# A change to a kernel

A Trainium2 kernel in raw Bass. Each change is traced through the code before it is run; then its result is given, and at the end why.

## The inputs

From the reference program:

~~~python
D_MODEL = 1024
BATCH = 1
SEQ = 512
DEPTH = 1
MIX_WIDTH = D_MODEL
ATTN_WIDTH = D_MODEL // 2
GDN_WIDTH = MIX_WIDTH - ATTN_WIDTH
DIFF_HEAD_DIM = 128
DIFF_QK_DIM = DIFF_HEAD_DIM // 2
DIFF_HEADS = ATTN_WIDTH // DIFF_HEAD_DIM
ATTN_BLOCK = 128
GDN_HEAD_DIM = 128
GDN_HEADS = GDN_WIDTH // GDN_HEAD_DIM
CONV_WIDTH = 4
GDN_CHUNK = 64
IN_COLS = 3 * ATTN_WIDTH + 4 * GDN_WIDTH + 2 * GDN_HEADS
N_KEYS = 128
N_EXPERTS = N_KEYS * N_KEYS
PEER_HEADS = 8
PEER_TOPK = 16
PEER_KEY_DIM = 256
PEER_HALF = PEER_KEY_DIM // 2
PEER_BLOCK = 128
MOD_CHUNKS = 6
NORM_EPS = 1e-6
NEG_INF = -1e30
kernel_name = "hymba_diffattn_gdn_peer_layer"
_drawn_inputs = setup_inputs
def setup_inputs(seed: int = 0) -> dict:
    key = jax.random.key(seed)
    ks = jax.random.split(key, 24)
    D = D_MODEL
    def nrm(k, shape, scale):
        return jax.random.normal(k, shape, jnp.float32) * scale
    dt = jnp.exp(jax.random.uniform(ks[10], (DEPTH, GDN_HEADS), jnp.float32,
                                    minval=math.log(1e-3), maxval=math.log(1e-1)))
    return {
        "x": nrm(ks[0], (BATCH, SEQ, D), 1.0),
        "c": nrm(ks[1], (BATCH, D), 1.0),
        "w_mod": nrm(ks[2], (DEPTH, D, MOD_CHUNKS * D), 0.5 * D ** -0.5),
        "b_mod": nrm(ks[3], (DEPTH, MOD_CHUNKS * D), 0.01),
        "pre_mix_gain": 1.0 + nrm(ks[4], (DEPTH, D), 0.02),
        "post_mix_gain": 1.0 + nrm(ks[5], (DEPTH, D), 0.02),
        "pre_ffn_gain": 1.0 + nrm(ks[6], (DEPTH, D), 0.02),
        "post_ffn_gain": 1.0 + nrm(ks[7], (DEPTH, D), 0.02),
        "w_in": nrm(ks[8], (DEPTH, D, IN_COLS), D ** -0.5),
        "conv_w": nrm(ks[9], (DEPTH, CONV_WIDTH, 3 * GDN_WIDTH), CONV_WIDTH ** -0.5),
        "a_log": jnp.log(jax.random.uniform(ks[11], (DEPTH, GDN_HEADS), jnp.float32,
                                             minval=1.0, maxval=16.0)),
        "dt_bias": dt + jnp.log(-jnp.expm1(-dt)),
        "lambda_q1": nrm(ks[12], (DEPTH, DIFF_QK_DIM), 0.1),
        "lambda_k1": nrm(ks[13], (DEPTH, DIFF_QK_DIM), 0.1),
        "lambda_q2": nrm(ks[14], (DEPTH, DIFF_QK_DIM), 0.1),
        "lambda_k2": nrm(ks[15], (DEPTH, DIFF_QK_DIM), 0.1),
        "attn_norm_gain": 1.0 + nrm(ks[16], (DEPTH, DIFF_HEAD_DIM), 0.02),
        "gdn_norm_gain": 1.0 + nrm(ks[17], (DEPTH, GDN_HEAD_DIM), 0.02),
        "w_out": nrm(ks[18], (DEPTH, MIX_WIDTH, D), MIX_WIDTH ** -0.5),
        "w_query": nrm(ks[19], (DEPTH, D, PEER_HEADS * PEER_KEY_DIM), D ** -0.5),
        "sub_keys": nrm(ks[20], (DEPTH, PEER_HEADS, 2, N_KEYS, PEER_HALF), PEER_HALF ** -0.5),
        "expert_down": nrm(ks[21], (DEPTH, N_EXPERTS, D), D ** -0.5),
        "expert_up": nrm(ks[22], (DEPTH, N_EXPERTS, D), D ** -0.5),
    }
def setup_inputs(seed=0):
    import zlib
    import numpy as np
    out = dict(_drawn_inputs(seed))
    spreads = {}
    factors = {'post_ffn_gain': 8.0, 'lambda_q2': 4.591, 'gdn_norm_gain': 3.018}
    for name, (base, spread) in spreads.items():
        noise = np.random.default_rng([zlib.crc32(name.encode()), seed]).standard_normal(out[name].shape)
        drawn = base * np.exp(spread * noise) if base else spread * noise
        out[name] = __import__('jax').numpy.asarray(drawn.astype(out[name].dtype))
    for name, factor in factors.items():
        out[name] = (out[name] * factor).astype(out[name].dtype)
    return out
~~~

## The kernel

This version passes the check below. Parts that the changes do not touch are left out, as marked.

~~~python
import math
from contextlib import ExitStack
import concourse.bass as bass
from concourse import mybir
F32 = mybir.dt.float32
F32R = mybir.dt.float32r
BF16 = mybir.dt.bfloat16
I32 = mybir.dt.int32
U32 = mybir.dt.uint32
ALU = mybir.AluOpType
ACT = mybir.ActivationFunctionType
AX_X = mybir.AxisListType.X
P = 128
D = 1024
SEQ = 512
KD = D // P
NB = SEQ // P
H = 4
HD = 128
QK = 64
CH = 128
NCH = SEQ // CH
CJ = 64
EPS = 1e-6
NEG = -1e30
LOWEST = -3.4e38
LAMBDA_INIT = 0.8 - 0.6 * math.exp(0.0)
PH = 8
TOPK = 16
N_TILES = 128
T_VA, T_Z, T_KQ, T_GDN, T_OUT, T_QUERY = 0, 4, 8, 16, 28, 36
SLOT0 = T_KQ + 2
N_MOD = 48
T_DOWN = 52
T_UP = T_DOWN + N_TILES
T_ALL = T_UP + N_TILES
RAW = 4
SPLIT = 2
AHEAD = RAW + 2
WSLOT = 4
BEST = [9 + 24 * b for b in range(NB)]
NG = NB - 1
TD = NG * P
ROWS = 8
PICKS = PH * TOPK
APICK = 8
MGROUP = 32
DOWN_BANK = (6, 7, 4, 5)
GATE_TILE = 116
# ... lines 50 to 55 stand in the diff
def mod_order(m):
    half, r = divmod(m, 24)
    return (3 * half + r % 2, r // 2) if r < 16 else (3 * half + 2, r - 16)
def build(nc, x, c, mod_tiles, mod_bias_col, gain_cols, in_tiles,
          ba_w, conv_col, a_log, dt_bias, lambdas, head_gain_cols, out_tiles, query_tiles, keys_t,
          expert_tiles, out):
    act_dram = nc.dram_tensor("act_scratch", (N_TILES, P, SEQ), F32).ap()
    gate_flat = nc.dram_tensor("gate_scratch", (CELLS + NG * P * PICKS,), F32).ap()
    gate_dram = gate_flat[0:CELLS].rearrange("(n p t) -> n p t", n=N_TILES, p=P)
    x1_dram = nc.dram_tensor("x1_scratch", (NB, P, D), F32).ap()
    with ExitStack() as ctx:
        def sem(name):
            return ctx.enter_context(nc.semaphore(name))
        cursor = [17408]
        def at(name, shape, dt, offset=None):
            size = 2 if dt == BF16 else 4
            for n in shape[1:]:
                size *= n
            offset = cursor[0] if offset is None else offset
            cursor[0] = offset + (size + 31) // 32 * 32
            assert cursor[0] <= 229344, (name, cursor[0])
            return nc.alloc_sbuf_tensor_at(name, shape, dt, offset=offset)
        ident = at("ident", [P, P], F32)
        acol = at("acol", [P, 2, KD], F32)
        bcol = at("bcol", [P, 2, KD], F32)
        gaincol = at("gaincol", [P, 4, KD], F32)
        modbcol = at("modbcol", [P, 6, KD], F32)
        small = at("small", [P, 64], F32)
        iota16 = at("iota16", [P, TOPK], BF16)
        iotaN = at("iotaN", [P, P], F32)
        gate_m_at = cursor[0]
        gate_m = at("gate_m", [P, D], F32)
        gate_f = at("gate_f", [P, D], F32)
        raw = at("raw", [P, RAW, D], F32)
        whi = at("whi", [P, SPLIT, D], F32R)
        wlo = at("wlo", [P, SPLIT, D], F32R)
        acts = cursor[0]
        act_hi = at("act_hi", [P, KD, SEQ], F32R)
        act_lo = at("act_lo", [P, KD, SEQ], F32R)
        phase = cursor[0]
        xn = at("xn", [P, NB, D], F32)
        kbeg = at("kbeg", [P, NB, 512], F32, phase)
        kdec = at("kdec", [P, NB, 512], F32)
        modx = at("modx", [P, 4, D], F32, phase)
        l2r = at("l2r", [P, 8, SEQ], F32, phase)
        modr = at("modr", [P, 8, D], F32)
        cursor[0] -= 4 * D * 4
        onat = at("onat", [P, NB, D], F32, cursor[0] - 4 * D * 4)
        xs2 = at("xs2", [P, NB, D], F32, cursor[0] - 4 * D * 4)
        kq = cursor[0]
        kaT = at("kaT", [P, H, SEQ], F32)
        qaT = at("qaT", [P, H, SEQ], F32)
        osq = at("osq", [P, NB * D], F32, kq)
        va_at = cursor[0]
        va = at("va", [P, NB, 512], F32)
        zs = at("zs", [P, NB, 512], F32)
        k_at = cursor[0] + 4 * SEQ * 4
        qkvT = at("qkvT", [P, 12, SEQ], F32)
        u = at("u", [P, NB, 512], F32, cursor[0] - 4 * SEQ * 4)
        t_base = cursor[0]
        Tm = at("Tm", [P, NB, 512], F32)
        TT = at("TT", [P, NB, 512], F32)
        PM = at("PM", [P, NB, 512], F32)
        after_t = cursor[0]
        bias = at("bias", [P, 2, 512], F32, t_base)
        pr = at("pr", [P, 2, 2, 512], F32)
        pT = at("pT", [P, 2, 512], F32)
        rel = at("rel", [P, 512], F32)
        negm = at("negm", [P, 512], F32)
        wk = at("wk", [P, 4, 512], F32, t_base + 2 * 512 * 4)
        vbeta = at("vbeta", [P, NB, 512], F32, after_t)
        c_row = at("c_row", [P, D], F32, after_t + D * 4)
        masks = at("masks", [P, 10, P], F32)
        state = at("state", [P, 512], F32)
        vnew = at("vnew", [P, 512], F32)
        ones = at("ones", [P, P], F32, cursor[0] - 512 * 4)
        mrow = at("mrow", [P, 576], F32, cursor[0] + 3 * P * 4)
        gsm = at("gsm", [P, 288], F32)
        baw = at("baw", [P, KD, 8], F32)
        modcol = at("modcol", [P, 6, KD], F32)
# ... lines 136 to 193 left out
        aout = at("aout", [P, 2, SEQ], F32)
# ... lines 195 to 334 left out
        s_act = sem("gelu_done")
        s_ast = [sem(f"act_stored{i}") for i in range(2)]
# ... lines 337 to 370 left out
        def _(sp):
            dq = sp.dma_start
            dq(c_row[:], c.partition_broadcast(P)).then_inc(s_crow, 16)
            for b in range(NB):
                dq(xn[:, b, :], x[b]).then_inc(s_x, 16)
            for dst, src in [(gaincol[:], gain_cols), (modbcol[:], mod_bias_col), (baw[:], ba_w)]:
                dq(dst, src).then_inc(s_c, 16)
            def load_mod(m):
                if m == 16:
                    sp.wait_ge(s_xT, KD)
                if 8 <= m < 16:
                    sp.wait_ge(s_modu, m - 7)
                if 20 <= m < 24:
                    sp.wait_ge(s_modu, m - 3)
                if m == 24:
                    sp.wait_ge(s_av, H * NB)
                if 26 <= m < 40:
                    sp.wait_ge(s_uw, NB)
                if 32 <= m < 40:
                    sp.wait_ge(s_modu, m - 7)
                dst, landed, _ = mod_slot(m)
                dq(dst, mod_tiles[m]).then_inc(landed, 16)
            def load_raw(n, src):
                if n >= RAW:
                    sp.wait_ge(s_lo, n - RAW + 1)
                dq(raw[:, n % RAW, :], src).then_inc(s_raw[n % RAW], 16)
            for m in range(16):
                load_mod(m)
                if m % 4 == 3:
                    for n in (m // 2 - 1, m // 2):
                        load_raw(n, in_tiles[4 * (n % 2) + n // 2])
            for dst, src in [(mrow[:, 0:48], conv_col),
                             (hgain, head_gain_cols),
                             (alog4, a_log.partition_broadcast(P)),
                             (dt4, dt_bias.partition_broadcast(P)),
                             (lam_in, lambdas.partition_broadcast(P))]:
                dq(dst, src).then_inc(s_hc, 16)
            for n in range(T_KQ, T_OUT):
                for m in range(2 * n, min(2 * n + 2, 24)):
                    load_mod(m)
                load_raw(n, in_tiles[n])
            for n in range(4):
                load_raw(T_OUT + n, out_tiles[n])
            gate_cells = gate_flat[0:CELLS].rearrange("(p q) -> p q", p=P)
            sp.wait_ge(s_zm, 1)
            for q in range(TD * P // (NB * SEQ)):
                dq(gate_cells[:, q * NB * SEQ:(q + 1) * NB * SEQ], zeros[:]).then_inc(s_zst, 16)
            for m in range(24, 32):
                load_mod(m)
            for n in range(4, 8):
                load_raw(T_OUT + n, out_tiles[n])
                for m in range(2 * n + 24, 2 * n + 26):
                    load_mod(m)
            sp.wait_ge(s_on, NB)
            for b in range(NB):
                dq(xn[:, b, :], x[b]).then_inc(s_xr, 16)
            for n in range(4):
                load_raw(T_QUERY + n, query_tiles[n])
            for b in range(NB):
                sp.wait_ge(s_x1[b], 1)
                dq(x1_dram[b], xn[:, b, :]).then_inc(s_x1o, 16)
            sp.wait_ge(s_hlo, 2 * KD)
            sp.wait_ge(s_x1o, 16 * NB)
            dq(keys[:], keys_t).then_inc(s_key, 16)
            for n in range(4, 16):
                load_raw(T_QUERY + n, query_tiles[n])
            for n in range(AHEAD):
                load_raw(T_DOWN + n, expert_tiles[n])
            def down_tiles(t0, count):
                with sp.Fori(0, count // 4) as i:
                    for j in range(4):
                        t = i * 4 + (t0 + j)
                        sp.wait_ge(s_act, t + 1)
                        dq(act_dram[t], aout[:, j % 2, :]).then_inc(s_ast[j % 2], 16)
                        sp.wait_ge(s_lo, t + (T_DOWN + AHEAD - RAW + 1))
                        slot = (T_DOWN + AHEAD + j) % RAW
                        dq(raw[:, slot, :], expert_tiles[t + AHEAD]).then_inc(s_raw[slot], 16)
            def gates_in(t, j):
                dq(a_in[:, j, :], act_dram[t, :, 0:TD]).then_inc(s_ain[j], 16)
                dq(g_in[:, j, :], gate_dram[t]).then_inc(s_gin[j], 16)
            down_tiles(0, 8)
            for m in range(40, N_MOD):
# ... lines 453 to 467 stand in the diff
                    sp.wait_ge(s_lo, t + (T_UP + AHEAD - RAW + 1))
                    dq(raw[:, slot, :], expert_tiles[t + (N_TILES + AHEAD)]).then_inc(s_raw[slot], 16)
                if gates_more:
                    sp.wait_ge(s_cf, t + RAW)
                    gates_in(t + 2 * RAW - 1, (j + RAW - 1) % RAW)
            for r in range(RAW - 1):
                sp.wait_ge(s_cf, r + 1)
                gates_in(r + RAW, r)
            with sp.Fori(0, N_TILES // 4 - 2) as i:
                for j in range(4):
                    up_tile(i * 4 + j, j, True, True)
            for b in range(NB):
                dq(x1[:, b, :], x1_dram[b]).then_inc(s_x1l, 16)
            for t in range(N_TILES - 8, N_TILES):
                up_tile(t, t % 4, t + AHEAD < N_TILES, t + 2 * RAW - 1 < N_TILES)
            for b in FINISH:
                for half in range(2):
                    if b == FINISH[-1] or half == 0:
                        sp.wait_ge(s_yo[b], half + 1)
                    if b == FINISH[-1]:
                        w = slice(half * 512, (half + 1) * 512)
                        dq(out[b][:, w], yo[:, b, w]).then_inc(s_out, 16)
                    elif half == 0:
                        dq(out[b], yo[:, b, :]).then_inc(s_out, 16)
            sp.wait_ge(s_out, 16 * (NB + 1))
        @block.gpsimd
        def _(pool):
            g = nc.gpsimd
            g.memset(ident[:], 0.0)
            g.memset(ones[:], 1.0)
            g.memset(small[:, 0:1], EPS)
            g.iota(xij[:, 0, :], pattern=[[0, P]], base=0, channel_multiplier=1)
            g.iota(xij[:, 1, :], pattern=[[1, P]], base=0, channel_multiplier=0)
            g.iota(rel[:], pattern=[[-1, 512]], base=384, channel_multiplier=1,
                   allow_small_or_imprecise_dtypes=True)
            g.iota(iota16[:], pattern=[[1, TOPK]], base=0, channel_multiplier=0,
                   allow_small_or_imprecise_dtypes=True)
            g.iota(iotaN[:], pattern=[[1, P]], base=0, channel_multiplier=0,
                   allow_small_or_imprecise_dtypes=True)
            g.iota(tokcol, pattern=[[P, NB]], base=0, channel_multiplier=1,
                   allow_small_or_imprecise_dtypes=True)
            g.drain()
            g.affine_select(out=ident[:], in_=ident[:], compare_op=ALU.not_equal, fill=1.0, base=0,
                            pattern=[[-1, P]], channel_multiplier=1).then_inc(s_pool, 1)
            def lo(n, j):
                pool.wait_ge(s_hi, n + 1)
                g.tensor_tensor(wlo[:, j % SPLIT, :], raw[:, j % RAW, :],
                                whi[:, j % SPLIT, :].bitcast(F32), ALU.subtract).then_inc(s_lo, 1)
            def lows(t0, t1):
                with pool.Fori(0, (t1 - t0) // RAW) as i:
                    for j in range(RAW):
                        lo(i * RAW + (t0 + j), t0 + j)
            def by_head(ap):
                return ap.rearrange("p (h n) -> p h n", h=H)
            pool.wait_ge(s_lo, T_KQ)
            lows(T_KQ, T_OUT)
            pool.wait_ge(s_sc, H * NB)
            g.memset(zeros[:], 0.0).then_inc(s_zm, 1)
            pool.wait_ge(s_kg, 2 * NB)
            for t in range(NB):
                q = qkvT[:, 0:H, t * P:(t + 1) * P]
                last = g.tensor_tensor(q, q, by_head(egT[:, t, :]), ALU.mult)
            last.then_inc(s_qg, 1)
            pool.wait_ge(s_uw, NB)
            for c in range(NCH - 1):
                pool.wait_ge(s_st, c + 1)
                g.tensor_tensor(by_head(carried), by_head(state[:]),
                                g_last[:, 4 * c:4 * c + 4].unsqueeze(2).to_broadcast([P, H, P]),
                                ALU.mult).then_inc(s_car, 1)
                if c == 1:
                    pool.wait_ge(s_ams, 2)
                for b in {1: (0,), 2: (1, 2, 3)}.get(c, ()):
                    o = by_head(onat[:, b, 0:512])
                    g.tensor_tensor(o, o, o_ms[:, 8 * b:8 * b + 4].unsqueeze(2).to_broadcast([P, H, P]),
                                    ALU.mult).then_inc(s_ona, 1)
            lows(T_OUT, T_QUERY)
            pool.wait_ge(s_xr, 16 * NB)
            for b in (0, 2):
                pool.wait_ge(s_yg, b // 2 + 1)
                g.tensor_tensor(xn[:, b, :], xn[:, b, :], xs2[:, b, :], ALU.add).then_inc(s_x1[b], 1)
            lows(T_QUERY, T_DOWN)
            for n in range(T_DOWN, T_DOWN + 2):
                pool.wait_ge(s_hi, n + 1)
                g.tensor_tensor(wlo4[:, n % WSLOT, :], raw[:, n % RAW, :],
                                whi4[:, n % WSLOT, :].bitcast(F32), ALU.subtract).then_inc(s_lo, 1)
            act_cells = act_dram.rearrange("n p s -> (n p s)").unsqueeze(1)
            expert_rows = expert_tiles.rearrange("n p d -> (n p) d")
            gate_cells = gate_flat.unsqueeze(1)
            pool.wait_ge(s_zst, 16 * TD * P // (NB * SEQ))
            for b in range(NG):
                for k in range(PICKS):
                    if k % MGROUP == 0:
                        pool.wait_ge(s_mrg, (b * PICKS + k) // MGROUP + 1)
# ... lines 561 to 566 stand in the diff
                        in_=merged[:, b, k:k + 1], in_offset=None).then_inc(s_sct[q % 2], 16)
            def gather_acts(q):
                if q >= 2:
                    pool.wait_ge(s_csp, q - 1)
                for k in range(q * APICK, (q + 1) * APICK):
                    g.indirect_dma_start(
                        out=asp[:, k:k + 1], out_offset=None, in_=act_cells,
                        in_offset=bass.IndirectOffsetOnAxis(ap=idx_act[:, k:k + 1], axis=0)
                    ).then_inc(s_asp[q % 2], 16)
            def gather_rows(q):
                for k in range(q * APICK, (q + 1) * APICK):
                    if k >= ROWS:
                        pool.wait_ge(s_axpy, k - ROWS + 1)
                    g.indirect_dma_start(
                        out=rows[:, k % ROWS, :], out_offset=None, in_=expert_rows,
                        in_offset=bass.IndirectOffsetOnAxis(ap=idx_row[:, k:k + 1], axis=0)
                    ).then_inc(s_rowl[k % ROWS // 2], 16)
            pool.wait_ge(s_idx, 1)
            gather_rows(0)
            for r in range(2):
                pool.wait_ge(s_ast[r], 16 * (N_TILES // 2))
            gather_acts(0)
            for q in range(1, PICKS // APICK):
                gather_acts(q)
                gather_rows(q)
        @block.scalar
        def _(act):
            sc = nc.scalar
            def hi(n):
                raw_wait(act, n)
                if n >= T_DOWN:
                    sc.copy(whi4[:, n % WSLOT, :], raw[:, n % RAW, :]).then_inc(s_hi, 1)
                    return
                if n >= SPLIT:
                    act.wait_ge(s_used, n - SPLIT + 1)
                sc.copy(whi[:, n % SPLIT, :], raw[:, n % RAW, :]).then_inc(s_hi, 1)
            act.wait_ge(s_crow, 16)
            sc.activation(gate_f[:], c_row[:], ACT.Silu).then_inc(s_cc, 1)
            act.wait_ge(s_pool, 1)
            sc.activation(rx[:, 0:1], eps_t, ACT.Sqrt)
            act.wait_ge(s_x, 16 * NB)
            for b in range(2):
                sc.activation(qkvT[:, 0:2, :], xn[:, b, :].rearrange("p (a n) -> p a n", a=2),
                              ACT.Square, accum_out=ssq[:, b:b + 1]).then_inc(s_ssq, 1)
                act.wait_ge(s_ssq, b + 1)
            act.wait_ge(s_xsd, 2)
            sc.activation(rstd, ssq, ACT.Sqrt, scale=1.0 / D, bias=eps_t).then_inc(s_rt, 1)
            act.wait_ge(s_rst, 1)
            for b in range(2):
                last = sc.mul(xn[:, b, :], xn[:, b, :], rstd[:, b:b + 1])
            last.then_inc(s_xs, 1)
            def x_copied(k):
                act.wait_ge(s_xT, k + 1)
                sc.copy(qkvT[:, k, :], bank[k][:]).then_inc(s_xcp, 1)
            def h_made(k):
                act.wait_ge(s_cols, k // 2 + 1)
                if k >= 4:
                    act.wait_ge(s_hlo, k - 3)
                if k < 2:
                    act.wait_ge(s_xT, k + 1)
                else:
                    act.wait_ge(s_xcp, k - 1)
                sc.activation(wk[:, k % 4, :], bank[k][:] if k < 2 else qkvT[:, k, :], ACT.Identity,
                              bias=bcol[:, 0, k:k + 1], scale=acol[:, 0, k:k + 1]).then_inc(s_hf, 1)
                act.wait_ge(s_hf, k + 1)
                sc.copy(act_hi[:, k, :], wk[:, k % 4, :]).then_inc(s_hhi, 1)
            hi(0)
            x_copied(2)
            x_copied(3)
            act.wait_ge(s_c, 16 * 3)
            act.wait_ge(s_xij, 1)
            h_made(0)
            h_made(1)
            hi(1)
            for k in range(4, KD):
                x_copied(k)
            sc.copy(baw_hi[:], baw[:]).then_inc(s_bas, 1)
            hi(2)
            h_made(2)
            h_made(3)
# ... lines 647 to 816 left out
            def y_square(b, half):
                return sc.activation(osq[:, (2 * b + half) * 512:(2 * b + half + 1) * 512],
                                     bank[4 * half + b][:], ACT.Square,
                                     accum_out=ssq2[:, 2 * b + half:2 * b + half + 1])
            for n in range(T_OUT + 4, T_OUT + 6):
                hi(n)
            for b in range(NB):
                y_square(b, 0)
            for n in range(T_OUT + 6, T_QUERY):
                hi(n)
            for b in range(NB + 1):
                if b < NB:
                    if b < NB - 1:
                        act.wait_ge(s_yb, b + 1)
                    else:
                        act.wait_ge(s_used, T_QUERY)
                    y_square(b, 1).then_inc(s_yq, 1)
                if b >= 1:
                    act.wait_ge(s_ym, b)
                    sc.activation(rstd[:, b - 1:b], rstd[:, b - 1:b], ACT.Sqrt).then_inc(s_yr, 1)
            def x1_square(b):
                act.wait_ge(s_x1[b], 1)
                sc.activation(osq[:, b * D:(b + 1) * D], xn[:, b, :], ACT.Square,
                              accum_out=ssq[:, b:b + 1]).then_inc(s_ssq, 1)
            def x1_sqrt(pair):
                act.wait_ge(s_msq, 1 + pair)
                r = rx[:, 2 * pair:2 * pair + 2]
                sc.activation(r, r, ACT.Sqrt).then_inc(s_rt, 1)
            def x1_scale(b):
                act.wait_ge(s_rx, b // 2 + 1)
                sc.mul(xs2[:, b, :], xn[:, b, :], rx[:, b:b + 1]).then_inc(s_xs, 1)
            x1_square(0)
            x1_square(1)
            hi(T_QUERY)
            x1_square(2)
            x1_sqrt(0)
            x1_square(3)
            x1_sqrt(1)
            x1_scale(2)
            hi(T_QUERY + 1)
            shifted(1, hfl2)
            for n in range(16):
                act.wait_ge(s_used, T_QUERY + n + 1)
                if n >= 2:
                    act.wait_ge(s_qs, n - 1)
                sc.copy(qTs[:, n % 2, :], bank[n % 4][:]).then_inc(s_qT, 1)
                hi(T_QUERY + n + 2)
            def hi_of_down(i, j, t0):
                n = T_DOWN + 3 + t0 + j
                act.wait_ge(s_raw[n % RAW], i * 16 + 16 * (n // RAW + 1))
                sc.copy(whi4[:, n % WSLOT, :], raw[:, n % RAW, :]).then_inc(s_hi, 1)
            def gelu_of(i, j, t0, guarded=True):
                act.wait_ge(s_used, i * 4 + (T_DOWN + t0 + j + 1))
                if guarded:
                    act.wait_ge(s_ast[j % 2], i * 32 + 16 * ((t0 + j) // 2))
                sc.activation(aout[:, j % 2, :], bank[DOWN_BANK[j]][:], ACT.Gelu).then_inc(s_act, 1)
            def down_tiles(t0, count):
                with act.Fori(0, count // 4) as i:
                    for j in range(4):
                        hi_of_down(i, j, t0)
                        gelu_of(i, j, t0)
            def picked_exp(b):
                act.wait_ge(s_best, b + 1)
                sc.activation(pick[:, 2, :], best[:].rearrange("p h k -> p (h k)"),
                              ACT.Exp).then_inc(s_gexp, 1)
            hi(T_DOWN + 2)
            for j in range(4):
                hi_of_down(0, j, 0)
                gelu_of(0, j, 0, j >= 2)
            at_tile = 4
            for b in range(NB):
                down_tiles(at_tile, BEST[b] - 1 - at_tile)
                at_tile = BEST[b] - 1
                picked_exp(b)
            down_tiles(at_tile, GATE_TILE - at_tile)
            gate_copy(1)
            down_tiles(GATE_TILE, N_TILES - 4 - GATE_TILE)
            def round_coef(t, j):
                act.wait_ge(s_cf, t + 1)
                sc.copy(chi[:, j % WSLOT, :], coef[:, j % WSLOT, :]).then_inc(s_chi, 1)
# ... lines 897 to 904 stand in the diff
                    round_coef(t + 3, j + 3)
                    n = T_UP + 3 + j
                    act.wait_ge(s_raw[n % RAW], i * 16 + 16 * (n // RAW + 1))
                    sc.copy(whi4[:, n % WSLOT, :], raw[:, n % RAW, :]).then_inc(s_hi, 1)
            with act.Fori(0, N_TILES // 4 - 1) as i:
                for j in range(4):
                    up_ahead(i * 4 + j, i, j, True)
            up_ahead(N_TILES - 4, N_TILES // 4 - 1, 0, True)
            def out_square(b, half):
                w = slice(half * 512, (half + 1) * 512)
                return sc.activation(yo[:, b, w], ysp[:, w] if b == NG else bank[2 * b + half][:],
                                     ACT.Square, accum_out=ssq2[:, 2 * b + half:2 * b + half + 1])
            for n, b in enumerate(FINISH):
                for half in range(2):
                    if b < NG:
                        act.wait_ge(s_yb, NB - 1 + 2 * b + half + 1)
                    elif half == 0:
                        act.wait_ge(s_axpy, PICKS)
                    last = out_square(b, half)
                last.then_inc(s_yq, 1)
                act.wait_ge(s_ym, NB + n + 1)
                sc.activation(rstd[:, b:b + 1], rstd[:, b:b + 1], ACT.Sqrt).then_inc(s_yr, 1)
        @block.tensor
        def _(pe):
            mm = nc.tensor.matmul
            def split_wait(n):
                pe.wait_ge(s_lo, n + 1)
            def column_tile(slot, out_bank, h_low=None, whi=whi, wlo=wlo):
                for k in range(KD):
                    if h_low is not None:
                        pe.wait_ge(s_hlo, h_low + k + 1)
                    w = slice(k * P, (k + 1) * P)
                    mm(out_bank[:], whi[:, slot, w], act_hi[:, k, :], start=(k == 0), stop=False)
                    mm(out_bank[:], whi[:, slot, w], act_lo[:, k, :], start=False, stop=False)
                    last = mm(out_bank[:], wlo[:, slot, w], act_hi[:, k, :], start=False,
                              stop=(k == KD - 1))
                last.then_inc(s_used, 1)
            def natural_tile(slot, q, banks, block_done=None):
                for b in range(NB):
                    for kk in range(2):
                        k = 2 * q + kk
                        w = slice(kk * 512, (kk + 1) * 512)
                        a = slice(b * P, (b + 1) * P)
                        mm(banks[b][:], act_hi[:, k, a], whi[:, slot, w], start=(k == 0), stop=False)
                        mm(banks[b][:], act_hi[:, k, a], wlo[:, slot, w], start=False, stop=False)
                        last = mm(banks[b][:], act_lo[:, k, a], whi[:, slot, w], start=False,
                                  stop=(k == KD - 1))
                    if block_done is not None and b < NB - 1:
                        last.then_inc(block_done, 1)
                last.then_inc(s_used, 1)
            pe.wait_ge(s_pool, 1)
            pe.wait_ge(s_ssq, 1)
            for _ in range(WARM):
                mm(bank[0][:, 0:P], ident[:], ident[:], start=True, stop=True)
            pe.wait_ge(s_xs, 1)
            pe.wait_ge(s_xsd, 3)
            for k in range(KD):
                for b in range(NB):
                    last = nc.tensor.transpose(bank[k][:, b * P:(b + 1) * P],
                                               xn[:, b, k * P:(k + 1) * P], ident[:])
                last.then_inc(s_xT, 1)
            for n in range(T_KQ):
                split_wait(n)
                pe.wait_ge(s_hlo, n // 2 * 2 + 2)
                if n < 2:
                    pe.wait_ge(s_xcp, (2, 6)[n])
                natural_tile(n % SPLIT, n // 2, bank[4:8] if n % 2 else bank[0:4])
            pe.wait_ge(s_nat, NB)
            pe.wait_ge(s_bas, 2)
            for k in range(KD):
                mm(bank[2][0:8, :], baw_hi[:, k, :], act_hi[:, k, :], start=(k == 0), stop=False)
                mm(bank[2][0:8, :], baw_hi[:, k, :], act_lo[:, k, :], start=False, stop=False)
                last = mm(bank[2][0:8, :], baw_lo[:, k, :], act_hi[:, k, :], start=False,
                          stop=(k == KD - 1))
            last.then_inc(s_baT, 1)
            for n in range(T_KQ, SLOT0):
                split_wait(n)
                column_tile(n % SPLIT, bank[n % 2])
            pe.wait_ge(s_bac, 1)
            for b in range(NB):
# ... lines 985 to 1267 left out
            def down_tile(i, j, free):
                t = i * 4 + j
                pe.wait_ge(s_lo, t + (T_DOWN + 1))
                if free:
                    pe.wait_ge(s_act, t - 3)
# ... lines 1273 to 1282 left out
            with pe.Fori(GATE_TILE // 4 - 1, N_TILES // 4) as i:
# ... lines 1284 to 1296 left out
            def up_tile(t, j, start):
                pe.wait_ge(s_lo, t + (T_UP + 1))
                pe.wait_ge(s_clo, t + 1)
                for b in range(NG):
                    if start and b == 2:
                        pe.wait_ge(s_act, N_TILES)
# ... lines 1303 to 1307 left out
            with pe.Fori(1, N_TILES // 4 - 1) as i:
                for j in range(4):
                    up_tile(i * 4 + j, j, False)
            for t in range(N_TILES - 4, N_TILES - LAST):
                up_tile(t, t % 4, False)
            for b in range(NG):
                for half in range(2):
                    for t in range(N_TILES - LAST, N_TILES):
# ... lines 1316 to 1318 left out
                        last = up_half(t, b, half, False, t == N_TILES - 1)
                    last.then_inc(s_yb, 1)
        @block.vector
        def _(dve):
# ... lines 1323 to 1702 left out
            split = [T_DOWN + 2]
# ... lines 1704 to 1743 left out
            def sparse_picks():
                ts(idx_row[:], esp[:], float(N_TILES * P), None, ALU.add)
                ts(idx_act[:], esp[:], float(SEQ), tokcol[:, NG:NB], ALU.mult, ALU.add)
                v.tensor_copy(gsp[:], pick[:, 2, :]).then_inc(s_idx, 1)
            def merge(b):
                for k in range(0, PICKS, 8):
# ... lines 1750 to 1754 left out
                stt(out=spare[:], in0=spare[:], scalar=float(CELLS + b * P * (PICKS - 1)), in1=cell[:],
# ... lines 1756 to 1763 left out
                for k in range(PICKS):
# ... lines 1765 to 1772 left out
            def retrieve(b):
# ... lines 1774 to 1788 left out
                assert split[0] == T_DOWN + BEST[b] + 1, (b, split[0] - T_DOWN)
# ... lines 1790 to 1828 left out
            dve.wait_ge(s_lo, T_DOWN + 2)
# ... lines 1830 to 1865 left out
            for t in range(N_TILES - 3):
                clo_of(t + 3)
                while added < min(PICKS, (t - 4) * 11 // 10):
# ... lines 1869 to 1871 left out
                if t + 5 < N_TILES:
                    coef_of(t + 5)
            while added < PICKS:
# ... lines 1875 to 1896 left out
def kernel(**inputs):
# ... lines 1898 to 1915 left out
    down = a["expert_down"][0].reshape(N_TILES, P, KD, P).transpose(0, 3, 2, 1).reshape(N_TILES, P, D)
    up = a["expert_up"][0].reshape(N_TILES, P, D)
    arrays = {
# ... lines 1919 to 1936 left out
        "expert_tiles": np.concatenate([down, up]),
# ... lines 1938 to 1948 left out
~~~

## The check

Each version is built for the chip and then run in the instruction-level simulator with its race detector on. The run must end, and the outputs must be finite and agree with the reference within bounds. A version can fail by a data race, a semaphore race, a deadlock, NaN or inf, wrong values, a read of memory that it has not written, or a refusal by the build. The simulator fills memory that was never written with NaN and refuses most reads of bytes that still belong to an earlier tile.

## Change 1, to the kernel above

~~~diff
--- before.py
+++ after.py
@@ -50,6 +50,8 @@
 GATE_BANK = (6, 0)
 CELLS = N_TILES * P * TD
 SGROUP = 8
+PER_TILE = 3
+FIRST_PACED = 14
 LAST = 2
 WARM = 10
 FINISH = (3, 0, 1, 2)
@@ -453,15 +455,19 @@
                 load_mod(m)
             down_tiles(8, N_TILES - 12)
             sp.wait_ge(s_idx, 1)
+            for t in range(N_TILES - 4, N_TILES):
+                sp.wait_ge(s_act, t + 1)
+                dq(act_dram[t], aout[:, t % 2, :]).then_inc(s_ast[t % 2], 16)
+                if t < N_TILES - 2:
+                    load_raw(T_DOWN + t + AHEAD, expert_tiles[t + AHEAD])
             for r in range(2):
                 sp.wait_ge(s_sct[r], 8 * PICKS * NG)
             for r in range(2):
-                sp.wait_ge(s_ast[r], 16 * 4)
+                sp.wait_ge(s_ast[r], 16 * (N_TILES // 2))
             for r in range(RAW):
                 gates_in(r, r)
-            down_tiles(N_TILES - 4, 4)
-            for r in range(2):
-                sp.wait_ge(s_ast[r], 16 * (N_TILES // 2))
+            for n in range(N_TILES - 2 + AHEAD, N_TILES + AHEAD):
+                load_raw(T_DOWN + n, expert_tiles[n])
             def up_tile(t, j, raw_more, gates_more):
                 slot = (T_UP + AHEAD + j) % RAW
                 if raw_more:
@@ -561,6 +567,9 @@
                     q = (b * PICKS + k) // SGROUP
                     if k % SGROUP == 0 and q >= 2:
                         pool.wait_ge(s_sct[q % 2], 16 * SGROUP * (q // 2))
+                    pace = FIRST_PACED + (b * PICKS + k) // PER_TILE
+                    if (b * PICKS + k) % PER_TILE == 0 and pace <= N_TILES - 3:
+                        pool.wait_ge(s_act, pace)
                     g.indirect_dma_start(
                         out=gate_cells,
                         out_offset=bass.IndirectOffsetOnAxis(ap=idx_cell[:, b, k:k + 1], axis=0),
@@ -897,8 +906,8 @@
             for j in range(4):
                 hi_of_down(0, j, N_TILES - 4)
                 gelu_of(0, j, N_TILES - 4)
-                if j >= 1:
-                    round_coef(j - 1, j - 1)
+            for j in range(3):
+                round_coef(j, j)
             def up_ahead(t, i, j, more):
                 if more:
                     act.wait_ge(s_used, t + T_UP)
~~~

### Trace

1. Hunks in order.
 - Constants: `PER_TILE = 3` and `FIRST_PACED = 14`, plain integers.
 - SP queue: stores of `aout` for tiles 124 to 127 now stand before the `s_sct` waits. Two `load_raw` calls go with them. The `s_ast` wait rises from `16 * 4` to `16 * (N_TILES // 2)`. `gates_in` follows it, then two more `load_raw` calls. The old `down_tiles(N_TILES - 4, 4)` goes.
 - Pool queue: some scatters first wait on `s_act`.
 - Scalar queue: `round_coef(0..2)` moves behind all four `gelu_of` calls.
 - No new buffer, shape or engine operand appears.

2. Are the stores the same set? `down_tiles(8, N_TILES - 12)` runs 116/4 = 29 trips, t = 8 to 123. The new loop does 124 to 127, each with `sp.wait_ge(s_act, t + 1)`, source `aout[:, t % 2, :]` and semaphore `s_ast[t % 2]`. 124 is even, so parity agrees with the old `j % 2`. Each parity receives 64 stores, 1024 in all, which is the new wait value. `gelu_of` for 126 waits `s_ast[0] >= 16*63`, met by even tiles 0 to 124; 127 waits `s_ast[1] >= 16*63`, met by odd tiles 1 to 125. One store is in flight per semaphore, so no increments of two stores can mix. The set closes.

3. Are the raw loads the same set? Tile t formerly loaded t+6, up to t = 127, thus relative tiles 130 to 133. The new loop loads 130 and 131 at t = 124 and 125. The later range is `range(132, 134)`.
 - With T_DOWN = 52, n = 182, 183, 184, 185, using slots 2, 3, 0, 1.
 - `load_raw` waits `s_lo >= n - 3` = 179, 180, 181, 182. The old form gave t + 55 = 179 to 182. Identical.
 - `lo` follows `hi`, because it first waits `s_hi >= n + 1`, so reaching that count also retires the scalar read of the slot.
 - `up_tile(0)` then fills slot (180+6)%4 = 2 with n = 186, next in order. The per-slot `s_raw` sequence is kept.
 The slot reuse closes on `sp.wait_ge(s_lo, n - RAW + 1)`.

4. Does the moved full-store wait make a cycle? `gates_in(0)` now needs `s_act` 128, hence down tile 127 on PE, hence `s_lo >= 127 + 53 = 180`, the low part of n = 179.
 - Scalar for tiles 124 to 127 makes hi of n = 179, 180, 181, 182. Raw 179, 180 and 181 were loaded at t = 121, 122, 123, before `s_idx`. Raw 182 is loaded after store 124, needing only gelu 124 and `s_lo` 179.
 - Load 183 needs `s_lo` 180, low part of 179, which tile 127 needs anyway.
 - Loads 184 and 185 need low parts of 180 and 181, which might stand behind coefficients on DVE. They are issued after `gates_in`, so stores 126 and 127 do not wait for them.
 So the chain needs nothing from the up phase except hi of 180 to 182, and those do not wait on `s_cf`.

5. Does scalar still close a loop? If the old `if j >= 1` rounding stood before gelu 126, it would wait `s_cf >= 1`, which needs `gates_in`, which needs gelu 127. The change removes exactly that: all four gelus first, then `for j in range(3): round_coef(j, j)`. The hi writes are safe: hi of n = 182 reuses `whi4` slot 2, last held by n = 178 (tile 126), and `gelu_of(0, 2, 124)` just before waits `s_used >= 52 + 126 + 1 = 179`. First `up_ahead` rounds t+3 = 3, so chi 0, 1, 2 then 3 stay in order.

6. Does DVE, unchanged, put `coef_of(0)` ahead of the low part of 179? Lines 1830 to 1865 and `coef_of` are left out. If it did, `gates_in` would wait on tile 127 and tile 127 on DVE: a hang. The printed lines hint otherwise. Old scalar rounding of coefficient 0 came after hi of 180, and the SP split leaves behind `gates_in` only those loads whose `s_lo` passes 180. The order cannot be proved from what is printed; it remains the open point.

7. Pool pacing. n = b*128 + k runs 0 to 383. At n = 0, pace 14; n = 3, 15; n = 126, 56; n = 333, 14 + 111 = 125, the last wait. n = 336 gives 126, skipped. The remaining scatters go unpaced. `s_act >= 125` needs gelu 124, which needs store 122 (done by SP before `s_idx`), and PE and DVE work. Can DVE or PE wait for Pool in that stretch? Pool's own low parts stop at `T_DOWN + 2`, and all of them precede the scatters. `idx_cell` and `merged` are indexed by b, so the printed lines show no reuse between blocks. Whether a left-out DVE line waits on `s_sct` is unseen. In printed lines `s_act` is only incremented by gelu, so its waits are monotonic.

8. Could SP's `s_idx` wait before store 124 now starve Pool? It stood there before too, and gelu 124 and 125 need stores 122 and 123 only. Pool therefore passes 125 even if SP still waits. `s_sct` per parity totals 16 * 192 = 8 * 384, matching the wait. Scatter semaphore throttling by `q >= 2` is unchanged.

9. DRAM order: `gates_in` reads `act_dram` after every store on both parities and `gate_dram` after the full `s_sct` counts. The Trainium skill's DMA page makes the full completion count the proof of landing, and both waits are for full counts. Writes of `a_in` and `g_in` come later than before, behind every earlier wait. `gather_acts` still has its own `s_ast` waits.

10. PE: `up_tile` at start still waits `s_clo` for its coefficients and `s_act >= N_TILES` before b = 2; neither condition is weakened by later rounding.

11. Weighing. Stores, loads, slots and counts match; the SP and scalar moves are consistent with each other, the scalar one being needed by the SP one. The riskiest new dependence is `gates_in` on all 128 gelus; it closes as far as scalar and SP go on the deferred `round_coef` and the deferred loads 132 and 133. A hang through the unseen DVE order is the leading residual. The forecast is a pass.

Verdict before the run: it passes the check (chance of passing: 83 in 100).

### Result

The version passed the check. It also gave the right result on a Trainium2 chip.

## Why change 1 passed

A near version deadlocked:

~~~text
DeadlockException: Deadlock detected!
simulate(): machine quiescent with 6 timeline(s) still parked — deadlock:
  Core 0: ACT waits for SP, SP waits for ACT.
  The program has branches, so an instruction said to be still to come may never run.
  Core 0: ACT is stuck at I-4162 (TensorCopy, kernel.py:874): raw_landed2 (Sem102) is 720 and must be >= 736. SP I-597 (DMACopy, kernel.py:398) would add 16, but comes 11 instructions after I-583, where SP is stuck; 2 more instructions would add to it.
[cut]
~~~

From that version to this one:

~~~diff
--- before.py
+++ after.py
@@ -459,4 +459,6 @@
                 sp.wait_ge(s_act, t + 1)
                 dq(act_dram[t], aout[:, t % 2, :]).then_inc(s_ast[t % 2], 16)
+                if t < N_TILES - 2:
+                    load_raw(T_DOWN + t + AHEAD, expert_tiles[t + AHEAD])
             for r in range(2):
                 sp.wait_ge(s_sct[r], 8 * PICKS * NG)
@@ -465,5 +467,5 @@
             for r in range(RAW):
                 gates_in(r, r)
-            for n in range(N_TILES - 4 + AHEAD, N_TILES + AHEAD):
+            for n in range(N_TILES - 2 + AHEAD, N_TILES + AHEAD):
                 load_raw(T_DOWN + n, expert_tiles[n])
             def up_tile(t, j, raw_more, gates_more):
~~~

The easiest place to break is the raw tile that ACT rounds just before the last down tile's gelu; n = 182 is itself up tile 2, since `T_UP` is 180. `hi_of_down(0, 3, N_TILES - 4)` handles n = 52 + 3 + 124 + 3 = 182 before `gelu_of` for tile 127, and it waits on slot 2 for 16 * (182 // 4 + 1) = 736. SP will not go past store 127 until `sp.wait_ge(s_act, t + 1)` sees 128.

The load of n = 182 must therefore come earlier on SP. The line `load_raw(T_DOWN + t + AHEAD, expert_tiles[t + AHEAD])` at t = 124 does that, needing only gelu 124 (`s_act` 125, for the store before it) and `s_lo` 179.

The near version left n = 182 to the range after `gates_in`. Its message shows `raw_landed2` at 720, which is 45 loads, the last being n = 178, with 736 required. SP's I-597, which would add 16, comes 11 instructions after I-583, where SP is stuck. SP's wait is likely the one for store 127, since ACT stops before that gelu; the message does not print SP's condition.

The other half is scalar order: the three `round_coef` calls now follow all four gelus, so no gelu waits on coefficients that need `gates_in`. The rule, a blocked in-order queue never reaches its later load, comes from the code and the message.

The trace in hindsight. The forecast was right. Step 4 decided it: it placed raw 182 "after store 124, needing only gelu 124 and `s_lo` 179", the placement whose absence hung the near version. Step 5 gave the matching scalar order. Step 6 rested on the left-out `coef_of` and on a hint from old order, and step 3's retirement of raw slots assumes unseen DVE low-part lines; step 7 left a possible DVE wait on `s_sct` unseen. The passing run settles those doubts for the simulated schedule: no cycle through DVE was met. No run without the scalar reordering is shown.

To carry over. When stores and prefetch loads on one DMA queue are split around a wait for the final tile, list each load that the final tile's producers still need and check that it is issued before that wait.
